# Two transformer blocks with mixed attention, gated recurrence and feed-forward layers

A Trainium2 kernel in raw Bass, and a series of changes to it. Each change is traced through the code, then its result is given.

The kernel runs two transformer blocks over 512 tokens with features on the partitions, keeping the residual in `h` and the operands of the big products as high and low parts in `nh`, `nl` and `bigr`. Weights arrive by DMA into four slots of `raw`; ScalarE writes the high part three units ahead in `hi_split`, GpSimd writes the low part, and each `products` call sums three matmuls per block in PSUM. The class `Schedule` traces the work in one program order and turns each dependency into a wait on a counting semaphore, such as `pe`, `act`, `dve`, `hi` or `use`. The dictionary `s.last` holds the mark of the last reader or writer of each buffer and bank. `loop` traces a body once without engines to learn the counts per pass, then emits it as a hardware loop whose carried marks are shifted back by one pass.

## The inputs

The reference program's inputs, by name, type and shape:

~~~text
x: float32 [1, 512, 1024]
mem: float32 [1, 256, 1024]
norm_mix_pre: float32 [1, 1024]
w_in: float32 [1, 1024, 5376]
w_pool_mix: float32 [1, 4, 128, 128]
pool_scale: float32 [1, 512]
w_pool_o: float32 [1, 512, 1024]
w_sb_o: float32 [1, 512, 1024]
norm_mem: float32 [1, 1024]
w_mem_kv: float32 [1, 1024, 512]
w_x_o: float32 [1, 256, 1024]
w_out: float32 [1, 1024, 1024]
norm_mix_post: float32 [1, 1024]
norm_ffn_pre: float32 [1, 1024]
w_ffn_in: float32 [1, 1024, 5632]
w_ffn_out: float32 [1, 2816, 1024]
norm_ffn_post: float32 [1, 1024]
positions_2: int32 [1, 512]
norm_mix_2: float32 [2, 1024]
norm_ffn_2: float32 [2, 1024]
hgrn_w_in_2: float32 [1, 1024, 4096]
hgrn_lower_bounds_2: float32 [1, 1024]
hgrn_out_norm_2: float32 [1, 128]
hgrn_w_out_2: float32 [1, 1024, 1024]
mla_w_in_2: float32 [1, 1024, 576]
mla_q_a_norm_2: float32 [1, 256]
mla_w_q_up_2: float32 [1, 256, 1536]
mla_kv_a_norm_2: float32 [1, 256]
mla_w_kv_up_2: float32 [1, 256, 2048]
mla_q_norm_2: float32 [1, 192]
mla_k_norm_2: float32 [1, 192]
mla_w_out_2: float32 [1, 1024, 1024]
ffn_w_up_2: float32 [2, 1024, 5632]
ffn_conv_w_2: float32 [2, 3, 5632]
ffn_conv_b_2: float32 [2, 5632]
ffn_w_down_2: float32 [2, 2816, 1024]
~~~

## The kernel

This version passes the check below. Parts that the changes do not touch are left out, as marked.

~~~python
from contextlib import ExitStack
import numpy as np
import concourse.bass as bass
from concourse import mybir
P = 128
S = 512
D = 1024
KD = D // P
M = 256
FF = 2816
NFF = FF // P
GROUPS = (12, NFF - 12)
EPS = 1e-6
NEG = -1.0e30
TB = S // P
TILE = S
BLOCKS = 8
UNIT = BLOCKS * P
UNIT_S = 2 * P
SLOTS = 4
LOGEXP, SIGMOID, SILU, TRIG = "natural_log_exp_and_others", "sigmoid_and_others", "silu_and_others", "trig_and_small"
LEVELS = (64, 32, 16, 8, 4, 2, 1)
ZOFF = (0, 512, 1024, 896)
ZW = 1280
INV_FREQ = (np.float32(10000.0) ** (-np.arange(0, 64, 2, dtype=np.float32) / np.float32(64.0))).astype(np.float32)
# ... lines 26 to 29 left out
ALU = mybir.AluOpType
ACT = mybir.ActivationFunctionType
AX_X = mybir.AxisListType.X
_COLS = (
# ... lines 34 to 40 left out
COL, NCOL = {}, 0
# ... lines 42 to 44 left out
class Count:
    START = 96
    def __init__(self, sem):
        self.sem, self.a, self.b = sem, self.START, 0
    def mark(self):
        return Mark(self, self.a, self.b)
class Mark:
    def __init__(self, count, a, b):
        self.count, self.a, self.b = count, a, b
class Absent:
    def nothing(self, *args, **kwargs):
        return None
    preload_act_table_set = matmul = transpose = activation = tensor_tensor = tensor_scalar = tensor_copy = nothing
    memset = copy_predicated = scalar_tensor_tensor = tensor_tensor_scan = tensor_reduce = reciprocal = nothing
ABSENT = Absent()
class Schedule:
# ... lines 61 to 74 left out
    def done(self, ins, name, by=1):
        c = self.c[name]
        if ins is not None:
            ins.then_inc(c.sem, by)
        c.a += by
        return Mark(c, c.a, c.b)
    def wait(self, eng, *marks):
        for mk in marks:
            if mk is not None:
                self.wait_value(eng, mk.count.sem, mk.a, mk.b)
    def wait_value(self, eng, sem, a, b):
        if eng is ABSENT:
            return
        key = id(sem)
        if b and self.looping:
            assert a > 0, "a wait's value stays positive"
            eng.wait_ge(sem, self.i * b + a)
        else:
            if self.seen.get(key, 0) >= a:
                return
            self.seen[key] = a
            eng.wait_ge(sem, a)
    def tables(self, name):
        if self.table != name:
            self.act.preload_act_table_set(name)
            self.table = name
    def loop(self, n, body):
        before = {k: (c.a, c.b) for k, c in self.c.items()}
        unit, last, table = self.unit_a, dict(self.last), self.table
        engines = self.pe, self.act, self.dve
        self.pe = self.act = self.dve = ABSENT
        body(0)
        self.pe, self.act, self.dve = engines
        if self.table != table:
            self.table = None
        step = {k: c.a - before[k][0] for k, c in self.c.items()}
        unit_step = self.unit_a - unit
        assert unit_step % SLOTS == 0
        names = {id(c): k for k, c in self.c.items()}
        carried = {k: mk for k, mk in self.last.items() if mk is not None and last.get(k) is not mk}
        for k, mk in carried.items():
            ahead = last.get(k)
            if ahead is not None and not (ahead.count is mk.count and ahead.a <= mk.a - step[names[id(mk.count)]]):
                for e in engines:
                    self.wait(e, ahead)
        for k, c in self.c.items():
            c.a, c.b = before[k][0], step[k]
        self.unit_a, self.unit_b = unit, unit_step
        self.last = dict(last)
        for k, mk in carried.items():
            st = step[names[id(mk.count)]]
            self.last[k] = Mark(mk.count, mk.a - st, st)
        self.looping = True
        if self.real is None:
            body(0)
        else:
            with self.real.Fori(0, n) as i:
                self.i = i
                body(i)
        self.looping, self.i = False, 0
        for k, c in self.c.items():
            c.a, c.b = before[k][0] + n * step[k], 0
        self.unit_a, self.unit_b = unit + n * unit_step, 0
        for k, mk in self.last.items():
            if mk is not None and mk.b:
                self.last[k] = Mark(mk.count, mk.a + (n - 1) * mk.b, 0)
class Memory:
    def __init__(self, nc, ctx):
        sb = lambda n, w, d=F32: ctx.enter_context(nc.sbuf_tensor(n, [P, w], d))
# ... lines 144 to 146 left out
        self.h = sb("residual", KD * TILE)
        self.nh = sb("normed_high", KD * TILE, F32R)
        self.nl = sb("normed_low", KD * TILE, F32R)
        self.par = sb("parameters", NCOL)
        self.big = sb("scratch", 20 * TILE)
        self.bigr = sb("operands_high_low", 2 * 12 * TILE, F32R)
        self.ss = sb("sum_of_squares", TILE)
        self.sq = sb("squares", 2 * TILE)
        self.rstd = sb("rstd", TILE)
        self.rstd2 = self.big[:, 19 * TILE:20 * TILE]
        self.small = sb("small", 64)
        self.g_bank = ctx.enter_context(nc.psum_tensor("ps_gemm", [P, 4 * 512], F32))
        self.a_bank = ctx.enter_context(nc.psum_tensor("ps_attend", [P, 4 * 512], F32))
        names = ("pe", "act", "dve", "hi", "use")
        self.sems = {n: ctx.enter_context(nc.semaphore(f"s_{n}")) for n in names}
        self.s_lo = ctx.enter_context(nc.semaphore("s_weights_low"))
        self.s_raw = [ctx.enter_context(nc.semaphore(f"s_raw{j}")) for j in range(SLOTS)]
        self.s_par = ctx.enter_context(nc.semaphore("s_parameters"))
        self.s_x = ctx.enter_context(nc.semaphore("s_x"))
        self.s_pos = ctx.enter_context(nc.semaphore("s_positions"))
        self.s_mem = ctx.enter_context(nc.semaphore("s_memory_input"))
        self.s_out = ctx.enter_context(nc.semaphore("s_outputs"))
    def col(self, name, k=0, n=1):
        c = COL[name]
        return self.par[:, bass.ds(k + c, n)] if not isinstance(k, int) else self.par[:, c + k:c + k + n]
    def gb(self, b, w=512, off=0):
        return self.g_bank[:, b * 512 + off:b * 512 + off + w]
    def ab(self, b, w=512, off=0):
        return self.a_bank[:, b * 512 + off:b * 512 + off + w]
HI_LEAD = 3
def hi_split(s, lead=HI_LEAD):
    m, act = s.m, s.act
    u, ub = s.unit_a + lead, s.unit_b
    if u >= s.n_units:
        return
    j = u % SLOTS
    w = UNIT_S if s.short(u) else UNIT
    s.wait_value(act, m.s_raw[j], 16 * (u // SLOTS + 1), 16 * (ub // SLOTS))
    s.wait_value(act, s.c["use"].sem, Count.START + u - SLOTS + 1, ub)
    ins = act.activation(m.wh[:, j * UNIT:j * UNIT + w], m.raw[:, j * UNIT:j * UNIT + w], ACT.Copy)
    s.done(ins, "hi")
def begin_unit(s):
    u, ub = s.unit_a, s.unit_b
    if s.split_ahead:
        s.split_ahead = False
    else:
        hi_split(s)
    s.wait_value(s.pe, s.c["hi"].sem, Count.START + u + 1, ub)
    s.wait_value(s.pe, s.m.s_lo, u + 1, ub)
    return (u % SLOTS) * UNIT
def end_unit(s, ins):
    s.unit_a += 1
    return s.done(ins, "use")
def products(s, out, base, pairs, start=True, stop=True):
    m, ins = s.m, None
    for n, (blk, xh, xl) in enumerate(pairs):
        c = base + blk * P
        for k, (w, x) in enumerate(((m.wh, xh), (m.wl, xh), (m.wh, xl))):
            ins = s.pe.matmul(out, w[:, c:c + P], x, start=start and n == 0 and k == 0,
                              stop=stop and n == len(pairs) - 1 and k == 2, skip_group_check=True)
    return ins
def full_tile(s, bank, xh, xl, width=TILE):
    if s.ready:
        return s.ready.pop(0)
    base = begin_unit(s)
    s.wait(s.pe, s.last.get(("g", bank)))
    pairs = [(kb, xh[:, kb * width:(kb + 1) * width], xl[:, kb * width:(kb + 1) * width]) for kb in range(KD)]
    return end_unit(s, products(s, s.m.gb(bank, width), base, pairs))
def add_square(s, src, j, first, marks, width=TILE):
    m = s.m
    sl = m.sq[:, (j % 2) * TILE:(j % 2) * TILE + width]
    s.wait(s.act, *marks)
    if first:
        s.wait(s.act, s.last.get("ss"))
        sq = s.done(s.act.activation(m.ss[:, 0:width], src, ACT.Square), "act")
        s.last["ss_sum"] = sq
        return sq
    s.wait(s.act, s.last.get(("sq", j % 2)))
    sq = s.done(s.act.activation(sl, src, ACT.Square), "act")
    s.wait(s.dve, sq, s.last["ss_sum"])
    su = s.done(s.dve.tensor_tensor(m.ss[:, 0:width], m.ss[:, 0:width], sl, ALU.add), "dve")
    s.last[("sq", j % 2)] = su
    s.last["ss_sum"] = su
    return sq
def make_rstd(s, out, size, bank, ss=None, ss_mark=None, width=TILE):
    m = s.m
    own = ss is None
    ss = m.ss[:, 0:width] if own else ss
    ps = bank[0][:, 0:width]
    s.wait(s.pe, s.last["ss_sum"] if own else ss_mark, s.last.get(bank[1]))
    mm = s.done(s.pe.matmul(ps, m.col("ones", 0, P), ss, start=True, stop=True), "pe")
    if own:
        s.last["ss"] = mm
    s.tables(LOGEXP)
    s.wait(s.act, mm)
    ln = s.done(s.act.activation(out, ps, ACT.Ln, bias=m.col("eps"), scale=1.0 / size), "act")
    s.last[bank[1]] = ln
    s.wait(s.act, ln)
    return s.done(s.act.activation(out, out, ACT.Exp, scale=-0.5), "act"), mm
def split(s, high, low, src, mark, key=None):
    s.wait(s.act, mark, s.last.get(key) if key else None)
    hi = s.done(s.act.activation(high, src, ACT.Copy), "act")
    s.wait(s.dve, hi, mark)
    lo = s.done(s.dve.tensor_tensor(low, src, high.bitcast(F32), ALU.subtract), "dve")
    return hi, lo
def normed_input(s, gain, rstd_mark, src, high, low, temp, width=TILE):
    m, lo = s.m, None
    for j in range(KD):
        t = temp[:, (j % 2) * TILE:(j % 2) * TILE + width]
        x = src[:, j * width:(j + 1) * width]
        s.wait(s.dve, rstd_mark, s.last.get(("sq", j % 2)))
        n = s.done(s.dve.scalar_tensor_tensor(out=t, in0=x, scalar=m.col(gain, j), in1=m.rstd2[:, 0:width],
                                              op0=ALU.mult, op1=ALU.mult), "dve")
        sl = slice(j * width, (j + 1) * width)
        _, lo = split(s, high[:, sl], low[:, sl], t, n)
        s.last[("sq", j % 2)] = lo
    s.wait(s.pe, lo)
    return lo
def operand_tile(s, gain, j, marks):
    m = s.m
    sl = slice(j * TILE, (j + 1) * TILE)
    h, hi, lo = m.h[:, sl], m.nh[:, sl], m.nl[:, sl]
    g = m.col(gain, j)
    s.wait(s.act, *marks, s.last.get("n_read"))
    a = s.done(s.act.activation(hi, h, ACT.Identity, scale=g), "act")
    s.wait(s.dve, a, *marks)
    s.last[("n", j)] = s.done(s.dve.scalar_tensor_tensor(out=lo, in0=h, scalar=g, in1=hi.bitcast(F32), op0=ALU.mult,
                                                         op1=ALU.subtract), "dve")
    add_square(s, h, j, j == 0, marks)
WIDE = 3
def wide_start(s):
    m = s.m
    bases = []
    for _ in range(WIDE):
        bases.append(begin_unit(s))
        s.unit_a += 1
    for b in range(WIDE):
        s.wait(s.pe, s.last.get(("g", b)))
    for kb in range(KD):
        sl = slice(kb * TILE, (kb + 1) * TILE)
        s.wait(s.pe, s.last[("n", kb)])
        for b, base in enumerate(bases):
            ins = products(s, m.gb(b), base, [(kb, m.nh[:, sl], m.nl[:, sl])], start=kb == 0, stop=kb == KD - 1)
            if kb == KD - 1:
                s.ready.append(s.done(ins, "use"))
    hi_split(s)
    s.split_ahead = True
    s.wait(s.act, s.last.get("rstd_read"))
    s.last["rstd"], _ = make_rstd(s, m.rstd[:, :], D, A(s, 3))
def scaled(s, dst, ps, pe, key, scale=1.0, free=None):
    s.wait(s.dve, pe, s.last["rstd"], s.last.get(free) if free else None)
    if scale == 1.0:
        ins = s.dve.tensor_tensor(dst, ps, s.m.rstd[:, :], ALU.mult)
    else:
        ins = s.dve.scalar_tensor_tensor(out=dst, in0=ps, scalar=scale, in1=s.m.rstd[:, :], op0=ALU.mult, op1=ALU.mult)
    d = s.done(ins, "dve")
    s.last[key] = d
    s.last["rstd_read"] = d
    return d
def A(s, k):
    return (s.m.ab(k), ("a", k))
def G(s, k):
    return (s.m.gb(k), ("g", k))
def attend_banks_free(s):
    s.wait(s.pe, *(s.last.get(("a", k)) for k in range(4)))
def project_out(s, xh, xl, into):
    for j in range(KD):
        pe = full_tile(s, j % 4, xh, xl)
        into(j, s.m.gb(j % 4), pe, ("g", j % 4))
    s.last["n_read"] = pe
def residual_add(s, j, ps, pe, key, gain):
    m = s.m
    h = m.h[:, j * TILE:(j + 1) * TILE]
    s.wait(s.dve, pe, s.last.get("h"))
    a = s.done(s.dve.tensor_tensor(h, h, ps, ALU.add), "dve")
    s.last[key] = a
    operand_tile(s, gain, j, (a,))
def keep_branch(s, j, ps, pe, key, acc=None):
    m = s.m
    f = m.big[:, j * TILE:(j + 1) * TILE]
    if acc is None:
        s.wait(s.act, pe, s.last.get("f"))
        a = s.done(s.act.activation(f, ps, ACT.Copy), "act")
    else:
        s.wait(s.dve, pe, acc)
        a = s.done(s.dve.tensor_tensor(f, f, ps, ALU.add), "dve")
    s.last[key] = a
    add_square(s, f, j, j == 0, (a,))
    return a
def post_norm_add(s, gain, next_gain):
    m = s.m
    s.wait(s.act, s.last.get("rstd2_read"))
    r, _ = make_rstd(s, m.rstd2, D, A(s, 3))
    for j in range(KD):
        sl = slice(j * TILE, (j + 1) * TILE)
        f, h = m.big[:, sl], m.h[:, sl]
        s.wait(s.dve, r)
        a = s.done(s.dve.scalar_tensor_tensor(out=f, in0=f, scalar=m.col(gain, j), in1=m.rstd2, op0=ALU.mult,
                                              op1=ALU.mult), "dve")
        s.last["rstd2_read"] = a
        s.wait(s.dve, a)
        a = s.done(s.dve.tensor_tensor(h, h, f, ALU.add), "dve")
        s.last["f"] = a
        operand_tile(s, next_gain, j, (a,))
def feed_forward(s, conv, read_out, during=None):
    m = s.m
    y = [m.big[:, (8 + k) * TILE:(9 + k) * TILE] for k in range(4)]
    tile0 = 0
    wide_start(s)
    for group, n in enumerate(GROUPS):
        def up_pair(k, idx):
            for half in range(2):
                b = 2 * k + half
                pe = full_tile(s, b, m.nh, m.nl)
                ps, out = m.gb(b), y[b]
                if conv is None:
                    d = scaled(s, out, ps, pe, ("g", b), free=("y", b))
                    if half == 0:
                        s.wait(s.act, d)
                        gate = s.done(s.act.activation(out, out, ACT.Silu), "act")
                    else:
                        t = y[2 * k]
                        s.wait(s.dve, d, gate)
                        prod = s.done(s.dve.tensor_tensor(t, t, out, ALU.mult), "dve")
                else:
                    c = 22 * half + tile0
                    w = lambda tap: m.col(f"conv_w{conv}", idx + (44 * tap + c))
                    u = (m.sq[:, 0:TILE], m.sq[:, TILE:2 * TILE])[half]
                    d = scaled(s, u, ps, pe, ("g", b), free=("sq", half))
                    s.wait(s.act, d, s.last.get(("y", b)))
                    e = s.done(s.act.activation(out, u, ACT.Identity, bias=m.col(f"conv_b{conv}", idx + c),
                                                scale=w(2)), "act")
                    s.wait(s.dve, e)
                    e = s.done(s.dve.scalar_tensor_tensor(out=out[:, 1:S], in0=u[:, 0:S - 1], scalar=w(1),
                                                          in1=out[:, 1:S], op0=ALU.mult, op1=ALU.add), "dve")
                    s.wait(s.dve, e)
                    e = s.done(s.dve.scalar_tensor_tensor(out=out[:, 2:S], in0=u[:, 0:S - 2], scalar=w(0),
                                                          in1=out[:, 2:S], op0=ALU.mult, op1=ALU.add), "dve")
                    s.last[("sq", half)] = e
                    if half == 0:
                        s.wait(s.act, e)
                        gate = s.done(s.act.activation(out, out, ACT.Silu), "act")
                    else:
                        s.wait(s.dve, gate, e)
                        prod = s.done(s.dve.tensor_tensor(y[2 * k], y[2 * k], out, ALU.mult), "dve")
                        s.last[("y", b)] = prod
            cols = bass.ds(idx * TILE, TILE)
            low = bass.ds(idx * TILE + 12 * TILE, TILE)
            _, lo = split(s, m.bigr[:, cols], m.bigr[:, low], y[2 * k], prod, "ff_read")
            s.last[("y", 2 * k)] = lo
            s.last["ff_before"], s.last["ff"] = s.last.get("ff"), lo
# ... lines 398 to 403 left out
        s.wait(s.pe, s.last["ff_before"])
        def down_unit(k, idx, open_bank=False):
            base, marks = begin_unit(s), []
            xh = m.bigr[:, bass.ds(idx * TILE, TILE)]
# ... lines 408 to 436 left out
    s.last["n_read"] = s.last["ff_read"]
def to_tokens(s, dst, src, mark, bank, key):
    m, nb = s.m, src.shape[1] // P
    s.wait(s.pe, mark, s.last.get(bank[1]))
    for b in range(nb):
        ins = s.pe.transpose(bank[0][:, b * P:(b + 1) * P], src[:, b * P:(b + 1) * P], m.col("ident", 0, P))
    t = s.done(ins, "pe")
    s.wait(s.act, t, s.last.get(key))
    e = s.done(s.act.activation(dst, bank[0][:, 0:nb * P], ACT.Copy), "act")
    s.last[bank[1]] = e
    return e
def copy_out(s, dst, bank, pe, key=None, scale=1.0):
    s.wait(s.act, pe, s.last.get(key) if key else None)
    e = s.done(s.act.activation(dst, bank[0][:, 0:dst.shape[1]], ACT.Copy, scale=scale), "act")
    s.last[bank[1]] = e
    return e
def memory_keys_values(s):
    m = s.m
    mem = m.big[:, 4 * TILE:8 * TILE]
    for e in (s.act, s.dve, s.pe):
        s.wait_value(e, m.s_par, 16, 0)
# ... lines 458 to 461 left out
    s.wait_value(s.dve, m.s_mem, 16, 0)
    high, low = m.bigr[:, 0:KD * M], m.bigr[:, KD * M:2 * KD * M]
    lo = normed_input(s, "g_mem", r, mem, high, low, m.sq, M)
    s.last["rstd2_read"] = lo
    keys, vt, vals = m.big[:, 0:2 * M], m.big[:, 2 * M:4 * M], m.big[:, 4 * M:6 * M]
    for j in range(4):
        pe = full_tile(s, j, high, low, M)
        dst = (keys, vt)[j // 2][:, (j % 2) * M:(j % 2 + 1) * M]
        e = copy_out(s, dst, G(s, j), pe)
        if j < 2:
            s.last["mem_keys"] = e
        else:
            s.last["mem_vals"] = to_tokens(s, vals[:, (j - 2) * M:(j - 1) * M], dst, e, A(s, 2), None)
    s.last["mem_read"] = pe
def pool_group(s, g):
    m = s.m
    p, a, b = m.big[:, 16 * TILE:17 * TILE], m.big[:, 17 * TILE:18 * TILE], m.rstd2
    bank = (g + 2) % 4
    pe = full_tile(s, bank, m.nh, m.nl)
    src, dst, last = p, a, scaled(s, p, m.gb(bank), pe, ("g", bank))
    for k in range(g + 1):
        w = 1 << k
        s.wait(s.dve, last, s.last.get("pool_ab"), s.last.get("pool_out"))
        s.done(s.dve.tensor_copy(dst[:, 0:w], src[:, 0:w]), "dve")
        last = s.done(s.dve.tensor_tensor(dst[:, w:S], src[:, w:S], src[:, 0:S - w], ALU.add), "dve")
        src, dst = dst, (b if dst is a else a)
    s.wait(s.dve, last)
    edge = s.done(s.dve.tensor_tensor(src[:, 0:16], src[:, 0:16], m.col("pool_edge", 16 * g, 16), ALU.mult), "dve")
    s.wait(s.dve, edge)
    mix = s.done(s.dve.scalar_tensor_tensor(out=src, in0=src, scalar=1.0 / (2 << g), in1=p, op0=ALU.mult,
                                            op1=ALU.subtract), "dve")
    def finish():
        s.wait(s.pe, mix, s.last.get(("g", bank)))
        mm = s.done(s.pe.matmul(m.gb(bank), m.col("w_mix", g * P, P), src, start=True, stop=True), "pe")
        s.last["pool_ab"] = mm
        s.wait(s.act, mm)
        y = s.done(s.act.activation(dst, m.gb(bank), ACT.Identity, scale=m.col("pool_scale", g)), "act")
        s.last[("g", bank)] = y
        o = (2 * KD * M) + g * TILE
        _, lo = split(s, m.bigr[:, o:o + TILE], m.bigr[:, o + 4 * TILE:o + 5 * TILE], dst, y)
        s.last["pool_out"] = s.last["rstd2_read"] = lo
    return finish
def memory_attention(s):
    m = s.m
    keys, vals = m.big[:, 0:2 * M], m.big[:, 4 * M:6 * M]
    xq = m.big[:, 4 * TILE:6 * TILE]
    prob = m.big[:, 6 * TILE:8 * TILE]
    pt = m.big[:, 8 * TILE:16 * TILE]
    s.wait(s.dve, s.last["mem_vals"])
    for j in range(2):
        pe = full_tile(s, j, m.nh, m.nl)
        e = scaled(s, xq[:, j * TILE:(j + 1) * TILE], m.gb(j), pe, ("g", j))
    s.wait(s.pe, e, s.last["mem_keys"])
    mx, nb, sm = m.small[:, 0:4], m.small[:, 4:8], m.small[:, 8:12]
    for tb in range(TB):
        s.wait(s.pe, s.last.get(("a", 0)), s.last.get(("a", 1)))
        for h in range(4):
            r, tile = 64 * (h % 2), h // 2
            out = m.ab(h % 2, M, (h // 2) * M)
            ins = s.pe.matmul(out, xq[r:r + 64, tile * TILE + tb * P:tile * TILE + (tb + 1) * P],
                              keys[r:r + 64, tile * M:(tile + 1) * M], start=h < 2, stop=h >= 2, skip_group_check=True)
        mm = s.done(ins, "pe")
        s.wait(s.dve, mm, s.last.get("x_small"))
# ... lines 525 to 529 left out
        for h in range(4):
            e = s.done(s.act.activation(prob[:, h * M:(h + 1) * M], m.a_bank[:, h * M:(h + 1) * M], ACT.Exp,
                                        bias=nb[:, h:h + 1], scale=0.125, accum_out=sm[:, h:h + 1]), "act")
        s.last[("a", 0)] = s.last[("a", 1)] = e
        s.wait(s.dve, e)
# ... lines 535 to 567 left out
def cross_branch_out(s):
    m = s.m
    y = m.big[:, 0:KD * TILE]
    s.wait(s.pe, s.last["x_out"])
    for u in range(2):
        base = begin_unit(s)
        for k in range(4):
            s.wait(s.pe, s.last.get(("g", k)))
            pairs = [(2 * k + kb, m.bigr[:, kb * TILE:(kb + 1) * TILE], m.bigr[:, (2 + kb) * TILE:(3 + kb) * TILE])
                     for kb in range(2)]
            ins = products(s, m.gb(k), base, pairs)
            if k < 3:
                pe = s.done(ins, "pe")
            else:
                pe = end_unit(s, ins)
            j = 4 * u + k
            s.last["merged"] = copy_out(s, y[:, j * TILE:(j + 1) * TILE], G(s, k), pe)
    s.last["x_read"] = pe
def stick_breaking(s):
# ... lines 587 to 596 left out
    def body(i):
# ... lines 598 to 695 left out
        s.last[("sb", 0)] = s.last[("sb", 1)] = s.last["vtok"] = mm
        _, lo = split(s, m.bigr[:, bass.ds(i * TILE + o_high, TILE)], m.bigr[:, bass.ds(i * TILE + o_low, TILE)],
                      m.ab(3), mm)
        s.last[("a", 3)] = lo
        s.last["sb_out"] = lo
    s.wait(s.dve, s.last["merged"])
    attend_banks_free(s)
    s.loop(4, body)
    s.last[("a", 1)] = s.last[("a", 2)] = s.last[("a", 0)]
def merge_branches(s):
    m = s.m
    o_high, o_low = 2 * KD * M + 8 * TILE, 2 * KD * M + 12 * TILE
    for j in range(0, KD, 2):
        gates = []
        for n in range(2):
            pe = full_tile(s, n, m.nh, m.nl)
            gt = m.sq[:, n * TILE:(n + 1) * TILE]
            d = scaled(s, gt, m.gb(n), pe, ("g", n), free=("sq", n))
            s.tables(SIGMOID)
            s.wait(s.act, d)
            gates.append(s.done(s.act.activation(gt, gt, ACT.Sigmoid), "act"))
        base = begin_unit(s)
        s.wait(s.pe, s.last["sb_out"])
        for n in range(2):
            gt = m.sq[:, n * TILE:(n + 1) * TILE]
            s.wait(s.pe, s.last.get(("g", 2 + n)))
            pairs = [(4 * n + kb, m.bigr[:, o_high + kb * TILE:o_high + (kb + 1) * TILE],
                      m.bigr[:, o_low + kb * TILE:o_low + (kb + 1) * TILE]) for kb in range(4)]
            ins = products(s, m.gb(2 + n), base, pairs)
            pe = end_unit(s, ins) if n else s.done(ins, "pe")
            y = m.big[:, (j + n) * TILE:(j + n + 1) * TILE]
            s.wait(s.dve, pe, gates[n], s.last["merged"])
            t = s.done(s.dve.tensor_tensor(gt, gt, m.gb(2 + n), ALU.mult), "dve")
            s.last[("g", 2 + n)] = t
            s.wait(s.dve, t)
            t = s.done(s.dve.tensor_tensor(y, y, gt, ALU.add), "dve")
            s.last[("sq", n)] = t
            s.last["merged"] = t
            sl = slice((j + n) * TILE, (j + n + 1) * TILE)
            _, lo = split(s, m.bigr[:, sl], m.bigr[:, (j + n + 8) * TILE:(j + n + 9) * TILE], y, t)
    s.last["n_read"] = pe
    s.wait(s.pe, lo)
    s.last["f"] = lo
def first_block(s):
    m = s.m
    memory_keys_values(s)
    s.wait_value(s.act, m.s_x, 16, 0)
    s.wait_value(s.dve, m.s_x, 16, 0)
    for j in range(KD):
        operand_tile(s, "g_mix_pre", j, ())
    wide_start(s)
    memory_attention(s)
    cross_branch_out(s)
    stick_breaking(s)
    merge_branches(s)
    project_out(s, m.bigr[:, 0:8 * TILE], m.bigr[:, 8 * TILE:16 * TILE],
                lambda j, ps, pe, key: keep_branch(s, j, ps, pe, key))
    s.last["ff_read"] = s.last["n_read"]
    post_norm_add(s, "g_mix_post", "g_ffn_pre")
    def read_out(group, j, ps, pe, key):
        if group == 0:
            f = m.big[:, j * TILE:(j + 1) * TILE]
            s.wait(s.act, pe, s.last.get("f"))
            e = s.done(s.act.activation(f, ps, ACT.Copy), "act")
            s.last[key] = e
            s.last["f_acc"] = e
        else:
            keep_branch(s, j, ps, pe, key, acc=s.last["f_acc"])
    feed_forward(s, None, read_out)
    post_norm_add(s, "g_ffn_post", "g_mix2_0")
def lower_bounds(s):
    m = s.m
    lb, e, oml = m.small[:, 16:24], m.small[:, 24:32], m.small[:, 32:40]
    raw = m.col("hgrn_lb", 0, 8)
    d = s.done(s.dve.tensor_tensor(e, raw, raw, ALU.subtract), "dve")
    s.wait(s.act, d)
# ... lines 772 to 780 left out
def recurrence(s):
    m = s.m
    t = lambda k: m.big[:, k * TILE:(k + 1) * TILE]
    key, qs, cum, sg, vt, vtok, diag, eg, kb_, tmp, o = (t(k) for k in range(11))
    xs = [t(11), t(12), t(17)]
    cross = m.big[:, 13 * TILE:13 * TILE + 768]
    qf, k0, q3 = t(15), m.big[:, 16 * TILE:16 * TILE + P], m.big[:, 16 * TILE + P:16 * TILE + 2 * P]
    blocks = lambda ap: ap.rearrange("p (c t) -> p c t", c=TB)
    s.wait(s.dve, s.last["lb"])
    s.last["diag"] = s.done(s.dve.memset(diag, 0.0), "dve")
# ... lines 791 to 793 left out
    def gate_chain(i, gate_before):
        d = scaled(s, tmp, m.gb(0), s.last["f_pe"], ("g", 0))
        s.tables(SIGMOID)
        s.wait(s.act, d)
        e = s.done(s.act.activation(tmp, tmp, ACT.Sigmoid), "act")
        dq = scaled(s, qs, m.gb(1), s.last["q_pe"], ("g", 1))
        s.wait(s.dve, e)
        d = s.done(s.dve.tensor_scalar(tmp, tmp, m.small[:, bass.ds(i + 32, 1)], m.small[:, bass.ds(i + 16, 1)],
                                       ALU.mult, ALU.add), "dve")
        s.wait(s.dve, d)
        k_in = s.done(s.dve.tensor_scalar(key, tmp, -1.0, 1.0, ALU.mult, ALU.add), "dve")
        d = s.done(s.dve.tensor_scalar(tmp, tmp, 2.0 ** -63, None, ALU.max), "dve")
        s.tables(SILU)
        s.wait(s.act, dq)
        e_q = s.done(s.act.activation(qs, qs, ACT.Silu), "act")
        if gate_before:
            s.wait(s.act, s.last["sg_in"])
            s.last["sg_ready"] = s.done(s.act.activation(sg, sg, ACT.Silu), "act")
        s.tables(LOGEXP)
        s.wait(s.act, d)
        e = s.done(s.act.activation(tmp, tmp, ACT.Ln), "act")
        s.wait(s.dve, e)
        c = s.done(s.dve.tensor_tensor_scan(cum, m.col("scan_keep", 0, S), tmp, 0.0, ALU.mult, ALU.add), "dve")
        return e_q, k_in, c
# ... lines 818 to 820 left out
    def distances(n):
        w, x = LEVELS[n], xs[n % 3]
        (g0, g1), (x0, x1) = halves(cum, w), halves(x, w)
        mid = g0[:, :, w - 1:w].broadcast_to([P, S // (2 * w), w])
        s.wait(s.dve, s.last.get(("xs", n % 3)))
        s.done(s.dve.tensor_tensor(x0, mid, g0, ALU.subtract), "dve")
        d = s.done(s.dve.tensor_tensor(x1, g1, mid, ALU.subtract), "dve")
        s.wait(s.act, d)
        return s.done(s.act.activation(x, x, ACT.Exp), "act")
    def factors(n, e):
        w, x = LEVELS[n], xs[n % 3]
        (x0, x1), (k0_, _), (_, q1) = halves(x, w), halves(key, w), halves(qs, w)
        s.wait(s.dve, e)
        s.done(s.dve.tensor_tensor(x0, x0, k0_, ALU.mult), "dve")
        return s.done(s.dve.tensor_tensor(x1, x1, q1, ALU.mult), "dve")
    def pair_scores(left, right, mark, bank):
        s.wait(s.pe, mark, s.last.get(("a", bank)))
        for c in range(TB):
            ins = s.pe.matmul(m.ab(bank, P, c * P), left[:, c * P:(c + 1) * P], right[:, c * P:(c + 1) * P],
                              start=c == 0, stop=c == TB - 1, skip_group_check=True)
        return s.done(ins, "pe")
    def keep_level(n, bank):
        mask = m.col("levels", n * P, P).bitcast(U32).unsqueeze(1).broadcast_to([P, TB, P])
        d = s.done(s.dve.copy_predicated(blocks(diag), mask, blocks(m.ab(bank))), "dve")
        s.last[("a", bank)] = d
        s.last["diag_sum"] = d
    def cross_factors(e_q, c):
        s.wait(s.act, c)
        e = s.done(s.act.activation(eg, cum, ACT.Exp), "act")
        last = blocks(cum)[:, :, P - 1:P].broadcast_to([P, TB, P])
        d = s.done(s.dve.tensor_tensor(blocks(kb_), last, blocks(cum), ALU.subtract), "dve")
        s.wait(s.act, d)
        e2 = s.done(s.act.activation(kb_, kb_, ACT.Exp), "act")
        s.wait(s.dve, e, e_q)
        s.done(s.dve.tensor_tensor(qf, qs, eg, ALU.mult), "dve")
        s.wait(s.dve, e2)
        d2 = s.done(s.dve.tensor_tensor(kb_, kb_, key, ALU.mult), "dve")
        s.wait(s.dve, d2)
        s.done(s.dve.tensor_scalar(k0, kb_[:, 0:P], eg[:, 2 * P - 1:2 * P], None, ALU.mult), "dve")
        return s.done(s.dve.tensor_scalar(q3, qf[:, 3 * P:4 * P], eg[:, 3 * P - 1:3 * P], None, ALU.mult), "dve")
    def cross_scores(d):
        s.wait(s.pe, d, s.last.get(("a", 1)), s.last.get(("a", 2)))
        for kk, qq, out, first in ((kb_[:, 0:P], qf[:, P:2 * P], 0, 1), (k0, qf[:, 2 * P:3 * P], 128, 0),
                                   (k0, q3, 256, 0), (kb_[:, P:2 * P], qf[:, 2 * P:3 * P], 384, 0),
                                   (kb_[:, P:2 * P], q3, 512, 1),
                                   (kb_[:, 2 * P:3 * P], qf[:, 3 * P:4 * P], 640, 0)):
            ins = s.pe.matmul(m.ab(1, P, out), kk, qq, start=bool(first), stop=False, skip_group_check=True)
        mm = s.done(ins, "pe")
        s.wait(s.act, mm)
        e = s.done(s.act.activation(cross, m.ab(1, 768), ACT.Copy), "act")
        s.last[("a", 1)] = s.last[("a", 2)] = e
        s.last["cross_ready"] = e
    def attend(i):
        s.wait(s.pe, s.last["vtok_ready"], s.last["diag_sum"], s.last["cross_ready"], s.last.get(("a", 3)))
        for c in range(TB):
            s.pe.matmul(m.ab(3, P, c * P), vtok[:, c * P:(c + 1) * P], diag[:, c * P:(c + 1) * P], start=c == 0,
                        stop=False, skip_group_check=True)
        for c, a, b in ((0, 0, 384), (1, 384, 640), (2, 640, 768)):
            ins = s.pe.matmul(m.ab(3, b - a, (c + 1) * P), vtok[:, c * P:(c + 1) * P], cross[:, a:b], start=False,
                              stop=c == 2, skip_group_check=True)
        mm = s.done(ins, "pe")
        s.last["vtok"] = s.last["attended"] = mm
        s.wait(s.act, mm, s.last.get("ss"), s.last.get("o"))
        q = s.done(s.act.activation(m.ss[:, :], m.ab(3), ACT.Square), "act")
        oc = s.done(s.act.activation(o, m.ab(3), ACT.Copy), "act")
        s.last[("a", 3)] = oc
        return q, oc
    def finish(i, q, oc):
        s.wait(s.act, s.last.get("rstd2_read"))
        r, mm2 = make_rstd(s, m.rstd2, P, A(s, 3), m.ss[:, :], q)
        s.last["ss"] = mm2
        s.wait(s.dve, r, oc)
        d = s.done(s.dve.scalar_tensor_tensor(out=o, in0=o, scalar=m.col("g_hgrn_out"), in1=m.rstd2,
                                              op0=ALU.mult, op1=ALU.mult), "dve")
        s.last["rstd2_read"] = d
        s.wait(s.dve, d, s.last["sg_ready"])
        d = s.done(s.dve.tensor_tensor(o, o, sg, ALU.mult), "dve")
        s.last["sg"] = d
        _, lo = split(s, m.bigr[:, bass.ds(i * TILE, TILE)], m.bigr[:, bass.ds(i * TILE + 8 * TILE, TILE)], o, d,
                      "ff_read")
        s.last["o"] = lo
    def head(i, before=None, after=True):
        e_q, k_in, c = gate_chain(i, before is not None)
        s.wait(s.dve, c)
        exps = {0: distances(0), 1: distances(1)}
        pe = full_tile(s, 2, m.nh, m.nl)
        if before is not None:
            qo = attend(before)
        v = scaled(s, vt, m.gb(2), pe, ("g", 2), free="vt")
        s.wait(s.pe, k_in)
        own = pair_scores(key, qs, e_q, 0)
        if before is not None:
            finish(before, *qo)
        f = factors(0, exps[0])
        exps[2] = distances(2)
        pe = full_tile(s, 3, m.nh, m.nl)
        s.last["sg_in"] = scaled(s, sg, m.gb(3), pe, ("g", 3), free="sg")
        s.last["vtok_ready"] = s.last["vt"] = to_tokens(s, vtok, vt, v, A(s, 2), "vtok")
        s.last[("a", 1)] = s.last[("a", 2)]
        s.wait(s.dve, own, s.last.get("attended"), s.last["diag"])
        s.dve.tensor_copy(m.small[:, 48:49], m.small[:, 16:17])
        keep_level(0, 0)
        crossed = cross_factors(e_q, c)
        marks = pair_scores(xs[0], xs[0], f, 3)
        s.last[("xs", 0)] = marks
        if after:
            s.last["f_pe"] = full_tile(s, 0, m.nh, m.nl)
        for n in range(1, len(LEVELS)):
            s.wait(s.dve, marks, s.last["diag_sum"])
            f = factors(n, exps[n])
            keep_level(n, 3 if n % 2 else 0)
            if n + 2 < len(LEVELS):
                exps[n + 2] = distances(n + 2)
            marks = pair_scores(xs[n % 3], xs[n % 3], f, 0 if n % 2 else 3)
            s.last[("xs", n % 3)] = marks
            if n == 1:
                cross_scores(crossed)
            if after and n == 3:
                s.last["q_pe"] = full_tile(s, 1, m.nh, m.nl)
        s.wait(s.dve, marks, s.last["diag_sum"])
        s.dve.tensor_copy(m.small[:, 48:49], m.small[:, 16:17])
        keep_level(len(LEVELS), 3)
    s.tables(LOGEXP)
    attend_banks_free(s)
    project_fq()
    head(0)
    s.loop(KD - 2, lambda i: head(i + 1, i))
    head(KD - 1, KD - 2, after=False)
    s.last[("a", 2)] = s.last[("a", 1)]
    s.last["n_read"] = s.last["sg_in"]
    s.tables(SILU)
    s.wait(s.act, s.last["sg_in"])
    s.last["sg_ready"] = s.done(s.act.activation(sg, sg, ACT.Silu), "act")
    finish(KD - 1, *attend(KD - 1))
    s.last["o_out"] = s.last["o"]
MLA_SIZE = 192
def rope_tables(s):
    m = s.m
    cos, sin = m.big[:, 18 * TILE:19 * TILE], m.big[:, 19 * TILE:20 * TILE]
    ang, k = m.big[:, 16 * TILE:17 * TILE], m.big[:, 17 * TILE:18 * TILE]
    pos = cos.bitcast(I32)
    R = slice(0, 64)
    two_pi = 2 * np.pi
    c1 = float(np.float32(6.28125))
    c2 = float(np.float32(np.round((two_pi - c1) * 2 ** 21) / 2 ** 21))
# ... lines 966 to 991 left out
def latent_attention(s):
# ... lines 993 to 996 left out
    R = slice(0, 64)
    kr, krsq = t(0), t(1)
    def rotate(dst, src, mark, bank, tmp):
        s.wait(s.pe, mark, s.last.get(bank[1]))
        mm = s.done(s.pe.matmul(bank[0], m.col("swap", 0, P), src, start=True, stop=True), "pe")
# ... lines 1002 to 1141 left out
    def attend(i, e):
        s.wait(s.pe, e, s.last["vtok_ready"], s.last.get(("a", 3)))
        for kb in range(TB):
            w = S - kb * P
            ins = s.pe.matmul(m.ab(3, w, kb * P), vtok[:, kb * P:(kb + 1) * P], pt[:, ZOFF[kb]:ZOFF[kb] + w],
                              start=kb == 0, stop=kb == 3, skip_group_check=True)
        mm = s.done(ins, "pe")
        s.last["pt"] = s.last["vtok"] = mm
        _, lo = split(s, m.bigr[:, bass.ds(i * TILE + 8 * TILE, TILE)], m.bigr[:, bass.ds(i * TILE + 16 * TILE, TILE)],
                      m.ab(3), mm)
        s.last[("a", 3)] = lo
        s.last["mla_out"] = lo
# ... lines 1154 to 1167 left out
def second_block(s):
# ... lines 1169 to 1182 left out
    conv_feed_forward(s, 1)
def conv_feed_forward(s, layer, gain=None, during=None):
    def read_out(group, j, ps, pe, key):
        if group and gain:
            residual_add(s, j, ps, pe, key, gain)
            return
        h = s.m.h[:, j * TILE:(j + 1) * TILE]
        s.wait(s.dve, pe, s.last.get("h"))
        a = s.done(s.dve.tensor_tensor(h, h, ps, ALU.add), "dve")
        s.last[key] = a
        if group:
            s.outputs.append(a)
        elif j == KD - 1:
            s.last["h"] = a
# ... lines 1197 to 1266 left out
    def mat(name, x):
        par[:x.shape[0], COL[name]:COL[name] + x.shape[1]] = x
# ... lines 1269 to 1288 left out
def feature_tiles(x):
    return np.ascontiguousarray(x.T.reshape(KD, P, x.shape[0]).transpose(1, 0, 2).reshape(P, -1))
N_SHORT = 4 * KD
# ... lines 1292 to 1305 left out
def build(nc, n_full, before):
    dram = lambda name, shape, dt=F32, kind="ExternalInput": nc.dram_tensor(name, shape, dt, kind=kind).ap()
# ... lines 1308 to 1314 left out
    with ExitStack() as ctx:
# ... lines 1316 to 1332 left out
        def _(sp):
            sp.dma_start(m.par[:, :], par).then_inc(m.s_par, 16)
            sp.dma_start(m.big[:, 4 * TILE:8 * TILE], memory).then_inc(m.s_mem, 16)
            def load(u, ahead, src, index, width):
                j = u % SLOTS
                if u >= SLOTS:
                    sp.wait_ge(m.s_lo, ahead + (u - SLOTS + 1))
                sp.dma_start(m.raw[:, j * UNIT:j * UNIT + width], src[bass.ds(ahead + index, 1)]
                             .rearrange("a p n -> (a p) n")).then_inc(m.s_raw[j], 16)
                if u == SLOTS - 1:
                    sp.dma_start(m.h[:, :], x).then_inc(m.s_x, 16)
                    sp.dma_start(m.big[0:64, 18 * TILE:19 * TILE].bitcast(I32), pos).then_inc(m.s_pos, 16)
            over_units(sp, load)
            for j, mark in enumerate(outputs):
                sp.wait_ge(mark.count.sem, mark.a)
                sl = slice(j * TILE, (j + 1) * TILE)
                sp.dma_start(out[:, sl], m.h[:, sl]).then_inc(m.s_out, 16)
            sp.wait_ge(m.s_out, 16 * KD)
        @block.gpsimd
        def _(pool):
            def low(u, ahead, src, index, width):
                j = u % SLOTS
                pool.wait_ge(m.sems["hi"], ahead + (Count.START + u + 1))
                sl = slice(j * UNIT, j * UNIT + width)
                pool.tensor_tensor(m.wl[:, sl], m.raw[:, sl], m.wh[:, sl].bitcast(F32), ALU.subtract)\
# ... lines 1358 to 1387 left out
~~~

## The check

Each version is built for the chip and then run in the instruction-level simulator with its race detector on. The run must end, and the outputs must be finite and agree with the reference within bounds. A version can fail by a data race (a PSUM bank conflict among them), a semaphore race, a deadlock, NaN or inf, wrong values, a read of memory that it has not written, or a refusal by the build. The simulator fills memory that was never written with NaN and refuses most reads of bytes that still belong to an earlier tile.

## Change 1, to the kernel above

~~~diff
--- before.py
+++ after.py
@@ -187,10 +187,7 @@
     s.done(ins, "hi")
 def begin_unit(s):
     u, ub = s.unit_a, s.unit_b
-    if s.split_ahead:
-        s.split_ahead = False
-    else:
-        hi_split(s)
+    hi_split(s)
     s.wait_value(s.pe, s.c["hi"].sem, Count.START + u + 1, ub)
     s.wait_value(s.pe, s.m.s_lo, u + 1, ub)
     return (u % SLOTS) * UNIT
@@ -289,8 +286,6 @@
             ins = products(s, m.gb(b), base, [(kb, m.nh[:, sl], m.nl[:, sl])], start=kb == 0, stop=kb == KD - 1)
             if kb == KD - 1:
                 s.ready.append(s.done(ins, "use"))
-    hi_split(s)
-    s.split_ahead = True
     s.wait(s.act, s.last.get("rstd_read"))
     s.last["rstd"], _ = make_rstd(s, m.rstd[:, :], D, A(s, 3))
 def scaled(s, dst, ps, pe, key, scale=1.0, free=None):
~~~

The change removes the `split_ahead` flag and the early `hi_split` at the end of `wide_start`, so that every `begin_unit` calls `hi_split` itself. Two things are to be checked: whether `hi_split` runs exactly once for each unit, so that `hi` reaches the value `begin_unit` waits for, and whether no `use` count that `hi_split` awaits depends on a later ScalarE instruction.

Let `wide_start` begin with `unit_a` = n. Its three `begin_unit` calls split units n+3, n+4 and n+5 (`HI_LEAD` is 3) and leave `unit_a` at n+3. The removed call split unit n+6, and the flag made the next `begin_unit` skip its own call. Popping `s.ready` does not move `unit_a`, so that `begin_unit` now splits the same unit n+6. Each unit still gets one split. The PE's wait there asks for the split of unit n+3, which `wide_start` has already issued.

The split of unit n+6 awaits `use` at `Count.START` + n+3. The last of these increments come from the three `s.done(ins, "use")` at `kb == KD - 1`. To reach them the PE needs `s.last[("n", kb)]`, from `operand_tile` work traced before, and the splits of units n to n+2, issued by the `begin_unit` calls of units n-3 to n-1. The ScalarE work that now comes first, such as `make_rstd`, waits in `s.wait` for marks that exist already. No `use` count that `hi_split` awaits here depends on a later ScalarE instruction, so no circle forms.

Verdict: it passes the check.

Result: the version passed the check.

## Change 2, to the kernel above

~~~diff
--- before.py
+++ after.py
@@ -903,9 +903,9 @@
         e_q, k_in, c = gate_chain(i, before is not None)
         s.wait(s.dve, c)
         exps = {0: distances(0), 1: distances(1)}
-        pe = full_tile(s, 2, m.nh, m.nl)
         if before is not None:
             qo = attend(before)
+        pe = full_tile(s, 2, m.nh, m.nl)
         v = scaled(s, vt, m.gb(2), pe, ("g", 2), free="vt")
         s.wait(s.pe, k_in)
         own = pair_scores(key, qs, e_q, 0)
@@ -917,7 +917,7 @@
         s.last["sg_in"] = scaled(s, sg, m.gb(3), pe, ("g", 3), free="sg")
         s.last["vtok_ready"] = s.last["vt"] = to_tokens(s, vtok, vt, v, A(s, 2), "vtok")
         s.last[("a", 1)] = s.last[("a", 2)]
-        s.wait(s.dve, own, s.last.get("attended"), s.last["diag"])
+        s.wait(s.dve, own, s.last.get("attended"))
         s.dve.tensor_copy(m.small[:, 48:49], m.small[:, 16:17])
         keep_level(0, 0)
         crossed = cross_factors(e_q, c)
~~~

The change moves `full_tile` for bank 2 behind `attend(before)` in `head`, and drops `s.last["diag"]` from the VectorE wait ahead of `keep_level(0, 0)`. Two things are to be checked: whether another wait on the `dve` semaphore orders the memset of `diag` before that `copy_predicated`, and whether nothing `attend` waits for depends on the tile that now follows it.

The memset of `diag` is counted on `dve`, and so, later, is the scan that gives `c` in `gate_chain`. `head` issues `s.wait(s.dve, c)` ahead of `keep_level(0, 0)`. This wait stands in VectorE's own queue, so only instructions in front of it can have raised `dve`, and the value of `c` needs all their increments, the memset's among them. The semaphore wait for `c` serves for this same-engine dependency between the memset and that `copy_predicated`. The dropped mark has `b` = 0, since `head` never sets `diag`, and `seen` already exceeds it after the wait for `c`, so `wait_value` emitted nothing for it.

On the PE, `attend(before)` waits for `vtok_ready`, `diag_sum`, `cross_ready` and `("a", 3)`, all left by the preceding `head`. Its two activations wait for its own `mm`, `ss` and `o`. None comes from bank 2 of group `g`. `attend` takes no weight unit, so the unit order stays, and the moved `hi_split` awaits a unit of the preceding tiles. `scaled` still receives the `pe` of bank 2.

Verdict: it passes the check.

Result: the version passed the check.

## Change 3, to the kernel above

~~~diff
--- before.py
+++ after.py
@@ -112,11 +112,10 @@
         assert unit_step % SLOTS == 0
         names = {id(c): k for k, c in self.c.items()}
         carried = {k: mk for k, mk in self.last.items() if mk is not None and last.get(k) is not mk}
-        for k, mk in carried.items():
-            ahead = last.get(k)
-            if ahead is not None and not (ahead.count is mk.count and ahead.a <= mk.a - step[names[id(mk.count)]]):
+        for k in carried:
+            if last.get(k) is not None:
                 for e in engines:
-                    self.wait(e, ahead)
+                    self.wait(e, last[k])
         for k, c in self.c.items():
             c.a, c.b = before[k][0], step[k]
         self.unit_a, self.unit_b = unit, unit_step
@@ -923,8 +922,6 @@
         crossed = cross_factors(e_q, c)
         marks = pair_scores(xs[0], xs[0], f, 3)
         s.last[("xs", 0)] = marks
-        if after:
-            s.last["f_pe"] = full_tile(s, 0, m.nh, m.nl)
         for n in range(1, len(LEVELS)):
             s.wait(s.dve, marks, s.last["diag_sum"])
             f = factors(n, exps[n])
@@ -935,8 +932,8 @@
             s.last[("xs", n % 3)] = marks
             if n == 1:
                 cross_scores(crossed)
-            if after and n == 3:
-                s.last["q_pe"] = full_tile(s, 1, m.nh, m.nl)
+            if after and n in (2, 4):
+                s.last["f_pe" if n == 2 else "q_pe"] = full_tile(s, 0 if n == 2 else 1, m.nh, m.nl)
         s.wait(s.dve, marks, s.last["diag_sum"])
         s.dve.tensor_copy(m.small[:, 48:49], m.small[:, 16:17])
         keep_level(len(LEVELS), 3)
@@ -947,7 +944,7 @@
     s.loop(KD - 2, lambda i: head(i + 1, i))
     head(KD - 1, KD - 2, after=False)
     s.last[("a", 2)] = s.last[("a", 1)]
-    s.last["n_read"] = s.last["sg_in"]
+    s.last["n_read"] = s.last["g_last"] = s.last["sg_in"]
     s.tables(SILU)
     s.wait(s.act, s.last["sg_in"])
     s.last["sg_ready"] = s.done(s.act.activation(sg, sg, ACT.Silu), "act")
~~~

The change makes `loop` wait for every earlier mark of a carried key, moves the `f_pe` and `q_pe` tiles to levels 2 and 4, and records `g_last`. Two things are to be checked: whether `head` takes its weight units in the order in which they are loaded, and whether every mark awaited at loop entry can be reached before the loop starts.

In `head` the tiles of banks 2 and 3 are taken before the level loop. `LEVELS` has seven entries, so `range(1, len(LEVELS))` gives n = 1 to 6, and both n = 2 and n = 4 occur once. Bank 0 (`f_pe`) is taken at 2 and bank 1 (`q_pe`) at 4, after banks 2 and 3. The old places gave the same sequence 2, 3, 0, 1, so each unit number still meets its own weights, and four units a pass satisfy `unit_step % SLOTS == 0`. Banks 0 and 1 were read by `scaled` in this head's `gate_chain`, whose marks `full_tile` awaits. The next `gate_chain` reads both results after they are issued.

`loop` copies `last = dict(self.last)` before the dry `body(0)`, so every `last[k]` is a mark of an instruction issued ahead of the loop. Those instructions wait for earlier marks, for loads and low parts made outside the three engines' queues, and for weight splits issued up to three units before. Each engine can therefore finish them before it passes the entry waits. `g_last` is stored after the loop and only repeats the mark of `sg_in`.

Verdict: it passes the check.

Result: the version passed the check.

## Change 4, to the kernel above

~~~diff
--- before.py
+++ after.py
@@ -112,11 +112,10 @@
         assert unit_step % SLOTS == 0
         names = {id(c): k for k, c in self.c.items()}
         carried = {k: mk for k, mk in self.last.items() if mk is not None and last.get(k) is not mk}
-        for k, mk in carried.items():
-            ahead = last.get(k)
-            if ahead is not None and not (ahead.count is mk.count and ahead.a <= mk.a - step[names[id(mk.count)]]):
+        for k in carried:
+            if last.get(k) is not None:
                 for e in engines:
-                    self.wait(e, ahead)
+                    self.wait(e, last[k])
         for k, c in self.c.items():
             c.a, c.b = before[k][0], step[k]
         self.unit_a, self.unit_b = unit, unit_step
~~~

The change drops the condition in `loop`, so that each engine waits at loop entry for the earlier mark of every carried key that has one. Two things are to be checked: whether every mark awaited there comes from work that can finish before the loop starts, and whether the first pass's shifted waits and the `seen` values stay consistent with those waits.

`loop` takes `last = dict(self.last)` before the dry `body(0)`, so each `last[k]` is the mark of an instruction placed before the loop. During the dry pass the engines are `ABSENT` and nothing is emitted. Work before the loop waits for earlier marks, and its weight units for splits that `hi_split` issued three units ahead on ScalarE. All of this precedes the entry waits in every queue. The three engines can stop there together, because no awaited count needs an instruction behind the stop.

A carried key enters pass i with the value `mk.a - st` plus i times `st`. The old test left the entry wait out only where both marks share a semaphore and `ahead.a` is at most `mk.a - st`, the value a wait in pass 0 asks for. The new waits are thus additions to the old set. They run with `looping` false and store `ahead.a` in `seen`; the counts only rise, so a later wait for no more than that is already met. Waits with `b` set bypass `seen` in every pass. `wait` alters no count, so the steps stay the same.

Verdict: it passes the check.

Result: the version passed the check.

## Change 5, on top of change 4

~~~diff
--- before.py
+++ after.py
@@ -490,12 +490,12 @@
     mix = s.done(s.dve.scalar_tensor_tensor(out=src, in0=src, scalar=1.0 / (2 << g), in1=p, op0=ALU.mult,
                                             op1=ALU.subtract), "dve")
     def finish():
-        s.wait(s.pe, mix, s.last.get(("g", bank)))
-        mm = s.done(s.pe.matmul(m.gb(bank), m.col("w_mix", g * P, P), src, start=True, stop=True), "pe")
+        s.wait(s.pe, mix, s.last.get(("g", g)))
+        mm = s.done(s.pe.matmul(m.gb(g), m.col("w_mix", g * P, P), src, start=True, stop=True), "pe")
         s.last["pool_ab"] = mm
         s.wait(s.act, mm)
-        y = s.done(s.act.activation(dst, m.gb(bank), ACT.Identity, scale=m.col("pool_scale", g)), "act")
-        s.last[("g", bank)] = y
+        y = s.done(s.act.activation(dst, m.gb(g), ACT.Identity, scale=m.col("pool_scale", g)), "act")
+        s.last[("g", g)] = y
         o = (2 * KD * M) + g * TILE
         _, lo = split(s, m.bigr[:, o:o + TILE], m.bigr[:, o + 4 * TILE:o + 5 * TILE], dst, y)
         s.last["pool_out"] = s.last["rstd2_read"] = lo
@@ -730,9 +730,10 @@
             t = s.done(s.dve.tensor_tensor(y, y, gt, ALU.add), "dve")
             s.last[("sq", n)] = t
             s.last["merged"] = t
-            sl = slice((j + n) * TILE, (j + n + 1) * TILE)
-            _, lo = split(s, m.bigr[:, sl], m.bigr[:, (j + n + 8) * TILE:(j + n + 9) * TILE], y, t)
     s.last["n_read"] = pe
+    for j in range(KD):
+        sl = slice(j * TILE, (j + 1) * TILE)
+        _, lo = split(s, m.nh[:, sl], m.nl[:, sl], m.big[:, sl], s.last["merged"], "n_read")
     s.wait(s.pe, lo)
     s.last["f"] = lo
 def first_block(s):
@@ -747,8 +748,7 @@
     cross_branch_out(s)
     stick_breaking(s)
     merge_branches(s)
-    project_out(s, m.bigr[:, 0:8 * TILE], m.bigr[:, 8 * TILE:16 * TILE],
-                lambda j, ps, pe, key: keep_branch(s, j, ps, pe, key))
+    project_out(s, m.nh, m.nl, lambda j, ps, pe, key: keep_branch(s, j, ps, pe, key))
     s.last["ff_read"] = s.last["n_read"]
     post_norm_add(s, "g_mix_post", "g_ffn_pre")
     def read_out(group, j, ps, pe, key):
~~~

The change moves the matmul in `finish` of `pool_group` to bank `g`, and has `merge_branches` split its sums into `nh` and `nl`, which `project_out` then reads. Two things are to be checked: whether `n_read` covers the last PE read of `nh` and `nl` before `split` overwrites them, and whether `s.last[("g", g)]` covers every earlier use of bank `g`.

`merge_branches` sets `s.last["n_read"] = pe`, the `end_unit` mark of its last product, before the new loop. The last tiles that read `nh` and `nl` stand earlier on the PE. The Trainium skill, page "TensorE: Matmul & The Clock Gate", says MATMULs complete in program order, so that mark covers them. `split` makes ScalarE wait for `merged` and `n_read` before it writes `nh`; VectorE waits for `hi` and so writes `nl` after it. `merged` is the last add into `big`, so its count covers all eight sums. `s.wait(s.pe, lo)` then holds `project_out` until the last of eight pairs is written, and its own `n_read` guards the next `operand_tile`.

Readers of a `gb` bank store their mark under `("g", bank)`: `scaled`, `copy_out` and `finish` do. Banks 0 and 1 of `wide_start` are read by `scaled` at the top of `memory_attention`. Bank 2 belongs to group 0, whose bank is (0 + 2) % 4 = 2, and its `scaled` follows at once. `finish` waits for `("g", g)`, writes bank `g`, and stores its reader `y` there for the next user.

Verdict: it passes the check.

Result: the version passed the check.

## Change 6, on top of change 5

~~~diff
--- before.py
+++ after.py
@@ -475,9 +475,8 @@
 def pool_group(s, g):
     m = s.m
     p, a, b = m.big[:, 16 * TILE:17 * TILE], m.big[:, 17 * TILE:18 * TILE], m.rstd2
-    bank = (g + 2) % 4
-    pe = full_tile(s, bank, m.nh, m.nl)
-    src, dst, last = p, a, scaled(s, p, m.gb(bank), pe, ("g", bank))
+    pe = full_tile(s, g, m.nh, m.nl)
+    src, dst, last = p, a, scaled(s, p, m.gb(g), pe, ("g", g))
     for k in range(g + 1):
         w = 1 << k
         s.wait(s.dve, last, s.last.get("pool_ab"), s.last.get("pool_out"))
@@ -748,7 +747,8 @@
     cross_branch_out(s)
     stick_breaking(s)
     merge_branches(s)
-    project_out(s, m.nh, m.nl, lambda j, ps, pe, key: keep_branch(s, j, ps, pe, key))
+    project_out(s, m.bigr[:, 0:8 * TILE], m.bigr[:, 8 * TILE:16 * TILE],
+                lambda j, ps, pe, key: keep_branch(s, j, ps, pe, key))
     s.last["ff_read"] = s.last["n_read"]
     post_norm_add(s, "g_mix_post", "g_ffn_pre")
     def read_out(group, j, ps, pe, key):
~~~

The change makes `pool_group` use bank `g` for its tile, and has `project_out` read `bigr` in place of `nh` and `nl`. Two things are to be checked: whether `bigr[:, 0:16 * TILE]` holds the high and low parts of the merged sums when `project_out` reads it, and whether a mark popped from `s.ready` belongs to the bank that `pool_group` reads.

In the version it starts from, `merge_branches` leaves its sums in `big`, and its only `split` writes `m.nh[:, sl]` and `m.nl[:, sl]`. `first_block` calls `project_out` directly afterwards, now on tiles 0 to 15 of `bigr`. `KD * M` is 2048, four tiles, so `memory_keys_values` used tiles 0 to 3 for `high` and 4 to 7 for `low`, and `cross_branch_out` reads its operands from tiles 0 to 3. `finish` of `pool_group` writes from `2 * KD * M`: high parts in tiles 8 to 11, low parts in 12 to 15. None of these is a merged sum. All eight output tiles multiply the weights by finite but foreign operands, and `keep_branch` and `post_norm_add` carry them into `h`.

`wide_start` leaves marks for banks 0, 1 and 2; `memory_attention` pops two. The third fitted only g = 0, whose old bank was 2. That call now reads bank 0, the first query tile, so the pooled branch is wrong as well. Neither fault stops the run; both show only in the output comparison, and the wrong operands of `project_out` alone spoil every tile.

Verdict: it gives wrong values.

Result: the version gave wrong values.

~~~text
output 0 (1, 512, 1024): relative error 1.407e+00 (under 2e-2 is asked for); farthest at (0, 275, 765): 138.3745880126953 for -121.61359405517578
~~~
